# A change to a kernel

A Trainium2 kernel in raw Bass. Each change is traced through the code before it is run; then its result is given, and at the end why.

## The inputs

From the reference program:

~~~python
D_MODEL = 1024
BATCH = 1
SEQ = 512
DEPTH = 1
DEC_BATCH = 8
DEC_SEQ = 4
PAST_LEN = 256
PAGE_SIZE = 128
HEAD_DIM = 64
H_A = 4
DSA_PAIRS = ((128, 1), (512, 4), (2048, 16))
H_B_GROUP = 2
H_B = H_B_GROUP * len(DSA_PAIRS)
H_C = 6
W_A = H_A * HEAD_DIM
W_B = H_B * HEAD_DIM
W_C = H_C * HEAD_DIM
N_BRANCH = 3
MLSTM_CHUNK = 64
FORGET_BIAS = 3.0
MOBA_BLOCK = 256
MOBA_TOPK = 3
MOBA_QCHUNK = 64
REL_BUCKETS = 32
REL_MAX_DIST = 2048
D_FF = ((8 * D_MODEL + 3 * 256 - 1) // (3 * 256)) * 256
SPLIT_SIZES = (W_A, W_A, W_A, W_A, H_A, H_A, W_B, W_B, W_B, W_C, W_C, W_C, N_BRANCH * D_MODEL)
N_IN = sum(SPLIT_SIZES)
SPLIT_IDX = [int(i) for i in np.cumsum(SPLIT_SIZES)[:-1]]
EPS = 1e-6
kernel_name = 'hybrid_mlstm_dilated_moba_decoder_step'
~~~

The reference program's inputs, by name, type and shape:

~~~text
x_prompt: float32 [1, 512, 1024]
x_sample: float32 [8, 4, 1024]
state_mlstm_C: float32 [1, 8, 4, 64, 64]
state_mlstm_n: float32 [1, 8, 4, 64]
state_mlstm_m: float32 [1, 8, 4]
cache_dsa_kv1: float32 [1, 8, 128, 2, 2, 64]
cache_dsa_kv2: float32 [1, 8, 256, 2, 2, 64]
cache_dsa_kv3: float32 [1, 8, 256, 2, 2, 64]
cache_moba_k: float32 [1, 20, 128, 6, 64]
cache_moba_v: float32 [1, 20, 128, 6, 64]
page_table: int32 [8, 2]
norm_mix: float32 [1, 1024]
w_in: float32 [1, 1024, 6408]
b_if: float32 [1, 8]
mlstm_gain: float32 [1, 256]
rel_bias: float32 [32, 12]
w_br_a: float32 [1, 256, 1024]
w_br_b: float32 [1, 384, 1024]
w_br_c: float32 [1, 384, 1024]
w_out: float32 [1, 1024, 1024]
norm_ffn: float32 [1, 1024]
w_gate_up: float32 [1, 1024, 5632]
w_down: float32 [1, 2816, 1024]
norm_final: float32 [1024]
~~~

## The kernel

This version passes the check below. Parts that the changes do not touch are left out, as marked.

~~~python
from contextlib import ExitStack
import numpy as np
import concourse.bass as bass
from concourse import mybir
ALU = mybir.AluOpType
ACT = mybir.ActivationFunctionType
AXX = mybir.AxisListType.X
F32 = mybir.dt.float32
F32R = mybir.dt.float32r
P = 128
D = 1024
KD = D // P
TP, NB, TB = 512, 8, 4
TS = NB * TB
T = TP + TS
HALF = (256, T - 256)
NT = TP // P
HD = 64
# ... lines 19 to 23 left out
REV = 640
NEG = -1e30
EPS = 1e-6
SCALE = HD ** -0.5
HEADS = 12
# ... lines 29 to 46 left out
C_ID, C_CM, C_SM, C_BM, C_NM = 0, 128, 256, 288, 296
# ... lines 48 to 74 left out
        self.eng, self.sem, self.n = eng, sem, 0
# ... lines 76 to 81 left out
    def then(self, ins):
        self.do(ins)
        self.sync()
class Side:
    END = 1e9
    def __init__(self, *programs):
        self.programs = [[next(p, self.END), p] for p in programs]
    def until(self, time):
        while True:
            first = min(self.programs, key=lambda p: p[0])
            if first[0] > time:
                return
            first[0] = next(first[1], self.END)
def build(nc, I, O, X):
    with ExitStack() as ctx:
# ... lines 97 to 101 left out
        def sem(name):
            if name not in sems:
                sems[name] = ctx.enter_context(nc.semaphore(name))
            return sems[name]
        class Map:
            def __init__(self, at, size=None):
                self.at = at
                self.end = top - 64 if size is None else at + size
            def __call__(self, name, shape, dt=F32):
                n = 4 * int(np.prod(shape[1:]))
                assert self.at + n <= self.end, (name, self.at, n, self.end)
                t = nc.alloc_sbuf_tensor_at(name, shape, dt, offset=self.at)
                self.at += n + (-n % 64)
                return t
        keep = Map(low)
        con = keep("con", [P, C_W])
        ident = con[:, C_ID:C_ID + P]
        rowc = keep("rowc", [HA, R_W])
        vecs = keep("vecs", [P, 26])
        ones = keep("ones", [P, P])
        eps = keep("eps", [P, 1])
        one = keep("one", [P, 1])
# ... lines 124 to 141 left out
        a_b = a_a + 14720
        a_s = a_b + 12288
        qT = Map(a_q)("qT", [P, 8, T])
# ... lines 145 to 153 left out
        va_tok = m("va_tok", [P, NT + 1, HA, HD + 1])
# ... lines 155 to 168 left out
        ssx = m("ssx", [P, NT + 1])
# ... lines 170 to 172 left out
        rb = m("rb", [33, HEADS])
# ... lines 174 to 185 left out
        hA = m("hA", [P, NT + 1, HA, HD])
        C0n = m("C0n", [P, NB, 2, HD + 1])
        QpA = m("QpA", [P, 2, NB, TS])
# ... lines 189 to 201 left out
        m = Map(a_k + 5 * TB4, 3 * TB4)
        kws = m("kws", [TS, HA * HD])
        hsq = m("hsq", [P, (NT + 1) * HA, HD])
        zp = Map(sq_at)("zp", [P, 2, TP])
        m = Map(a_b, 12288)
# ... lines 207 to 221 stand in the diff
        m = Map(a_v)
        y_hi, y_lo = (m(n, [P, 8, T], F32R) for n in ("y_hi", "y_lo"))
        mg_hi = m("mg_hi", [P, KD, T], F32R)
        mt = m("mt", [P, 2, T])
        mg_lo = Map(a_q)("mg_lo", [P, KD, T], F32R)
        m = Map(region)
# ... lines 228 to 232 left out
        acc = ctx.enter_context(nc.psum_tensor("acc", [P, 8, 512], F32))
# ... lines 234 to 247 left out
        n_proj = len(blocks)
# ... lines 249 to 282 left out
        holder, before = {}, {}
# ... lines 284 to 336 left out
        def products(pe, side, w, x_hi, x_lo, kx=0, part=None, late=False):
# ... lines 338 to 387 left out
        def store_tok(pool, t):
            pool.wait_ge(sem("tok_done"), 2 * t + 2)
            prompt, sample = token_place(t)
# ... lines 391 to 393 left out
            if name[1] == "b":
# ... lines 395 to 399 left out
                pool.dma_start(dst, sample).then_inc(done, 16)
            else:
# ... lines 402 to 405 left out
                pool.dma_start(dst, sample).then_inc(done, 16)
# ... lines 407 to 418 left out
            widths.append(off)
# ... lines 420 to 427 stand in the diff
            return Sb[:, u % 2, 0:widths[u]] if u < ND else Sc[:, (u - ND) % 5, 0:widths[u]]
# ... lines 429 to 436 stand in the diff
            ring_count.append((ring_count[n - 4] if n >= 4 else 0) + (16 if q < 3 else 256))
        def ring_tiles(what, q):
            n = ring_order.index((what, q))
# ... lines 440 to 445 stand in the diff
        def x_pair(b):
# ... lines 447 to 452 stand in the diff
                def beside():
                    yield 2.6
                    sp.wait_ge(sem("rstd_done"), 2)
                    for h in range(HA):
                        p = par(h)
                        sp.dma_start(C0n[p:p + HD, :, h // 2, 0:HD], I["state_mlstm_C"][0, :, h].rearrange("b k v -> k b v")).then_inc(sem("st_in"), 16)
                        sp.dma_start(C0n[p:p + HD, :, h // 2, HD], I["state_mlstm_n"][0, :, h].rearrange("b k -> k b"),
                                     allow_slow_non_contiguous=True).then_inc(sem("st_in"), 16)
                    for g in range(3):
                        yield 4 + g
                        n = LW[g]
                        sp.dma_start(o_skv[g][0, :, 0:n - TB].rearrange("b w s h d -> b (w s h d)"),
                                     caches[g][0, :, TB:n].rearrange("b w s h d -> b (w s h d)")).then_inc(sem("moved_up"), 16)
# ... lines 466 to 472 stand in the diff
                        if n < 4:
                            sp.wait_ge(sem("o_mm"), len(segs))
                            sp.wait_ge(sem("new4"), 2)
                            sp.wait_ge(sem("v_stored"), 32 * 6)
                        else:
                            was, qq = ring_order[n - 4]
# ... lines 479 to 485 stand in the diff
                            src = caches[q].rearrange("o b (c p) s h d -> p (o b c) s (h d)", p=P)
                            sp.dma_start(ring[n % 4][:, 0:c, :], src[:, :, s, :]).then_inc(ring_in[n % 4], 16)
                        else:
                            cache = I["cache_moba_k"] if what == "k" else I["cache_moba_v"]
                            for m, page in enumerate(pages):
                                src = cache[0, bass.ds(page, 1)].rearrange("o p h d -> p (o h d)")
                                sp.dma_start(ring[n % 4][:, m, :], src[:, P * (q - 3):P * (q - 2)]).then_inc(ring_in[n % 4], 16)
                        if n == 3:
                            sp.wait_ge(sem("rev_out"), 16)
                            for head in range(HEADS):
# ... lines 496 to 498 left out
                                src = bass.AP(X["rev"].tensor, REV * head + TP - 1 - w,
# ... lines 500 to 502 left out
                side = Side(beside())
                sp.dma_start(con[:, C_ID:C_ID + P], X["con"][:, C_ID:C_ID + P]).then_inc(sem("con_in"), 16)
                for i in (0, 1, NT, 2, 3):
                    if i < NT:
                        sp.dma_start(x_tok[:, i, :], I["x_prompt"][0, P * i:P * (i + 1), :]).then_inc(sem(f"x_in{i}"), 16)
# ... lines 508 to 512 left out
                sp.dma_start(con[:, P:C_W], X["con"][:, P:C_W]).then_inc(sem("masks_in"), 16)
# ... lines 514 to 517 left out
                sp.dma_start(scan[:, :, :], X["scan"]).then_inc(sem("row_in"), 16)
                sp.dma_start(rowc[:, :], X["rowc"]).then_inc(sem("row_in"), 16)
                sp.dma_start(oh[:, :, :], X["oh"]).then_inc(sem("oh_in"), 16)
                sp.dma_start(rb[0:32, :], I["rel_bias"]).then_inc(sem("oh_in"), 16)
# ... lines 522 to 525 left out
                for i in range(NT + 1):
                    sp.wait_ge(sem("y_left"), i + 1)
                    sp.wait_ge(sem("y_right"), i + 1)
                    if i < NT:
                        sp.dma_start(o_yp[0, P * i:P * (i + 1), :], o_st[:, i, :]).then_inc(sem("y_stored"), 16)
                    else:
                        sp.dma_start(o_ys.rearrange("b t d -> (b t) d"), o_st[0:TS, i, :]).then_inc(sem("y_stored"), 16)
                sp.wait_ge(sem("moved_up"), 48)
                sp.wait_ge(sem("y_stored"), 16 * (NT + 1))
# ... lines 535 to 551 stand in the diff
                                        ALU.mult).then_inc(sem("xg_made"), 1)
# ... lines 553 to 563 stand in the diff
                    pool.dma_start(tab_d[2 * g:2 * g + 2, :], tab[0:2, g, :]).then_inc(sem("tab_out"), 16)
# ... lines 565 to 569 left out
                pool.dma_start(o_sm.rearrange("o b h -> (o h) b"), m_row[:, TP + TB - 1:T:TB],
# ... lines 571 to 598 left out
                bias_tiles(TTc[:, :, :], 6, sem("ttc_in"))
# ... lines 600 to 614 stand in the diff
                        st.then(nc.gpsimd.tensor_tensor(mt[:, 0, :], mt[:, 0, :], gated_part(k, c), ALU.add))
                    nc.gpsimd.nop().then_inc(sem("mg_done"), 1)
# ... lines 617 to 622 left out
            @blk.tensor
# ... lines 624 to 630 stand in the diff
                        n = P if i < NT else TS
                        pe.wait_ge(sem("diag_done"), i + 1)
                        out = acc[:, 6, P * i:P * i + n] if i < NT else acc[:, 7, 64:64 + TS]
                        nc.tensor.matmul(out, ones[0:n, :], diag[0:n, i, 0:n], start=True, stop=True).then_inc(sem("rstd_mm"), 1)
# ... lines 635 to 641 stand in the diff
                        if n >= 2:
                            pe.wait_ge(sem("tab_ev"), 2 * (n - 1))
                        heads = rb[:, 2 * (kind - 1):2 * kind] if kind else rb[:, 6:HEADS]
# ... lines 645 to 648 left out
                def turn():
                    for t, w in enumerate(turns):
# ... lines 651 to 654 left out
                        src = turned_from(t)
# ... lines 656 to 660 left out
                        nc.tensor.transpose(acc[0:TS, 2, 0:P], src[:, TP:T], ident).then_inc(sem("tok_tr"), 1)
                def mlstm():
# ... lines 663 to 770 left out
                def turn_p(n):
# ... lines 772 to 775 left out
                    src = scores_in(u)
# ... lines 777 to 789 left out
                def attention():
                    for u in range(ND + 1):
                        for c in range(3):
                            if u < ND:
                                yield unit_time(u, (1 + c) / 16)
                                scores(unit_segs[u][c])
                        for c in range(3):
                            if u >= 1:
                                yield T_DIL + u + (5, 8, 12)[c] / 16
                                turn_p(unit_segs[u - 1][c])
                                yield T_DIL + u + (7, 11, 15)[c] / 16
                                outputs(unit_segs[u - 1][c])
                    for c in range(NU - ND + 3):
                        u = ND + c
                        if u < NU:
                            yield unit_time(u, 0)
                            scores(unit_segs[u][0])
                        if 3 <= c:
                            yield unit_time(u, 0.25)
                            outputs(unit_segs[u - 3][0])
                        if 2 <= c < NU - ND + 2:
                            yield unit_time(u, 0.75)
                            turn_p(unit_segs[u - 2][0])
                def sample():
# ... lines 814 to 820 left out
                    def turn_k(n):
# ... lines 822 to 825 left out
                        tiles, done, count = ring_tiles("k", q)
# ... lines 827 to 834 left out
                    for n in range(6 * NB):
                        m, b = divmod(n, NB)
                        q = Q_ORDER[m]
                        yield T_SA + T_QK + n * D_QK
# ... lines 839 to 841 left out
                        if b == 0:
# ... lines 843 to 849 stand in the diff
                    for half in range(2):
                        ins = nc.tensor.matmul(acc[:, 6 + half, 0:HALF[half]], ones[:, :], two(ssq, half), start=True, stop=True)
                    ins.then_inc(sem("ssq_mm"), 1)
                def sample_outputs():
                    yield T_SA + T_P
                    pe.wait_ge(sem("p4"), 1)
                    for c in range(6):
                        ins = nc.tensor.transpose(acc[:, 3 + c // 4, P * (c % 4):P * (c % 4 + 1)],
                                                  S4[:, c // 2, P * (c % 2):P * (c % 2 + 1)], ident)
# ... lines 859 to 886 stand in the diff
                        ins = nc.tensor.transpose(x_bank(k, i // 2)[:, P * (i % 2):P * (i % 2 + 1)],
                                                  x_tok[:, i, P * k:P * (k + 1)], ident)
# ... lines 889 to 892 left out
                nc.tensor.transpose(acc[:, 7, 0:26], vrow[:, :], ident[0:26, 0:26]).then_inc(sem("v_tr"), 1)
# ... lines 894 to 905 left out
                side = Side(rstd_rows(), bias_rows(), turn(), mlstm(), attention(), sample(), sample_outputs(), second_norm())
# ... lines 907 to 912 left out
                def tile_split(w):
                    if w == 0:
                        return first_tile
# ... lines 916 to 922 stand in the diff
                        return lambda half, k: pe.wait_ge(sem("h2_lo_done"), k + 1)
# ... lines 924 to 957 left out
            def _(act):
                a = Steps(act, sem("act_step"))
                def rstd_rows():
                    yield 0.1
                    act.wait_ge(sem("h_lo_done"), KD + 4)
                    for b in (4, 5):
                        nc.scalar.copy(*x_pair(b)).then_inc(sem("xt_act"), 1)
                    squares(3), squares(NT)
                    nc.scalar.activation(ssx[:, :], ssx[:, :], ACT.Sqrt, bias=eps[:, :], scale=1.0 / D).then_inc(sem("std_done"), 1)
                    yield 1.3
                    act.wait_ge(sem("rstd_mm"), NT + 1)
                    nc.scalar.copy(rstd[:, 0:TP], acc[:, 6, :]).then_inc(sem("rstd_done"), 1)
                    nc.scalar.copy(rstd[:, TP:T], acc[:, 7, 64:64 + TS]).then_inc(sem("rstd_done"), 1)
                def bias_rows():
                    for n, kind in enumerate((1, 2, 3, 0)):
# ... lines 973 to 975 left out
                        nc.scalar.copy(tab[0:m, n, 0:512], acc[0:m, b, 0:512]).then_inc(sem("tab_ev"), 1)
# ... lines 977 to 983 stand in the diff
                        name, i = kinds[w]
                        if t in k_stores and k_stores.index(t) >= 2:
                            n = k_stores.index(t)
# ... lines 987 to 990 left out
                        src, ssrc = acc[:, 2, 0:TP], acc[0:TS, 2, 0:P]
                        if name == "va":
                            src = src.rearrange("p (i h d) -> p i h d", h=2, d=HD)
                            ssrc = ssrc.rearrange("p (h d) -> p h d", d=HD)
                        else:
                            src = src.rearrange("p (i c) -> p i c", c=P)
                        nc.scalar.copy(pr, src).then_inc(sem("tok_done"), 1)
                        yield w + 1 + 13 / 16
                        act.wait_ge(sem("tok_tr"), 2 * t + 2)
                        nc.scalar.copy(sa, ssrc).then_inc(sem("tok_done"), 1)
                def mlstm():
# ... lines 1002 to 1004 left out
                    nc.scalar.activation(rB[:, :], rB[:, :], ACT.Ln, bias=one[0:HA, :]).then_inc(sem("ln_done"), 1)
# ... lines 1006 to 1014 left out
                    for h in range(HA):
                        yield 4.1 + 0.2 * h
                        act.wait_ge(sem("g_mm"), h + 1)
                        nc.scalar.copy(G[:, h, :], acc[:, 4 + h, :]).then_inc(sem("g_ev"), 1)
# ... lines 1019 to 1021 left out
                    for u in range(HA * NT):
                        h, i = divmod(u, NT)
# ... lines 1024 to 1030 stand in the diff
                            nc.scalar.copy(zp[p:p + HD, h % 2, :], kT[p:p + HD, h // 2, 0:TP]).then_inc(sem("zp_in"), 1)
                        yield T_ML + h + (-0.1, 0.12, 0.24, 0.36)[i]
# ... lines 1033 to 1049 left out
                    nc.scalar.activation(rs[:, :], rs[:, :], ACT.Sqrt, bias=eps[:, :], scale=1.0 / HD).then_inc(sem("rs_std"), 1)
# ... lines 1051 to 1079 left out
                def attention():
# ... lines 1081 to 1115 left out
                def sample():
                    for n in range(6 * NB):
                        yield T_SA + T_QK + (n - 0.5) * D_QK
                        act.wait_ge(sem("kt_tr"), n + 1)
                        if n >= 2:
                            act.wait_ge(sem("qk4"), n - 1)
                        w = P * NC4[Q_ORDER[n // NB]]
# ... lines 1123 to 1143 stand in the diff
                            yield w + 1.2
                            act.wait_ge(sem("mg_done"), k + 1)
                            nc.scalar.activation(mg_hi[:, k, :], mt[:, 0, :], ACT.Copy, scale=0.5).then_inc(sem("mg_hi_done"), 1)
                    for k in range(KD):
                        yield n_merge + k + 1.03
                        act.wait_ge(acc_ev, sum_at[n_merge + k] + 2)
                        nc.scalar.activation(h_hi[:, k, :], xT[:, k, :], ACT.Copy, scale=vecs[:, 8 + k:9 + k]).then_inc(sem("h2_hi_done"), 1)
                        if k >= 2:
                            act.wait_ge(sem("ssq2_done"), k - 1)
                        nc.scalar.activation(sq[:, k % 2, :], xT[:, k, :], ACT.Square).then_inc(sem("sq2_done"), 1)
                def feed():
# ... lines 1155 to 1159 left out
                    for w in range(n_wout, n_gu):
# ... lines 1161 to 1167 left out
                        else:
                            k = 2 * j + r - 2
                            act.wait_ge(sem("s_done"), k + 1)
                            nc.scalar.copy(s_hi[:, k, :], gx[:, r - 2, :]).then_inc(sem("s_hi_done"), 1)
# ... lines 1172 to 1188 left out
                                             scale=vecs[:, k:k + 1]).then_inc(sem("h_hi_done"), 1)
                act.dma_start(vrow[0:8, :], I["norm_mix"].rearrange("o (k p) -> (o k) p", p=P)).then_inc(sem("vec_in"), 16)
# ... lines 1191 to 1201 stand in the diff
                act.wait_ge(sem("xs_tr"), 1)
                nc.scalar.copy(xT[:, :, TP:T], acc[:, 7, 0:KD * TS].rearrange("p (k n) -> p k n", n=TS)).then_inc(sem("xs_ev"), 1)
# ... lines 1204 to 1206 left out
                side = Side(rstd_rows(), bias_rows(), turn(), mlstm(), attention(), gates(), sample(), sample_softmax(), merge(), feed())
# ... lines 1208 to 1214 left out
                nc.scalar.activation(rt[:, 0:NT], acc[:, 7, 0:NT], ACT.Sqrt, bias=eps[:, :], scale=1.0 / D).then_inc(sem("rt_std"), 1)
# ... lines 1216 to 1223 left out
            def _(dve):
                v = Steps(dve, sem("dve_step"))
                def evac(w, half):
                    if w < n_proj:
                        name, i = kinds[w]
                        idx, src, ready = summed(w, half)
# ... lines 1230 to 1253 left out
                    elif w < n_merge and info[w][0] == "gate":
                        _, j, r = info[w]
                        idx, src, ready = summed(w, half)
# ... lines 1257 to 1265 left out
                    elif w < n_merge:
                        k = info[w][1]
                        g, n = gs[(k // 2) % 2], k % 2
                        for c in ((0,) if half == 0 else (1, 2)):
# ... lines 1270 to 1274 left out
                            for hf in range(2):
                                idx, src, ready = summed(w, 2 * c + hf)
# ... lines 1277 to 1281 left out
                    elif w < n_wout:
                        k = w - n_merge
                        idx, src, ready = summed(w, half)
# ... lines 1285 to 1291 left out
                    elif w < n_gu:
# ... lines 1293 to 1301 left out
                        idx, src, ready = summed(w, half)
# ... lines 1303 to 1305 left out
                        if half == 1 and r >= 2:
                            dve.wait_ge(acc_ev, idx + 1)
                            v.then(nc.vector.tensor_tensor(gx[:, r - 2, :], gx[:, r - 2, :], sg[:, r - 2, :], ALU.mult))
                            nc.vector.nop().then_inc(sem("s_done"), 1)
                    else:
# ... lines 1311 to 1314 left out
                        idx, src, ready = summed(w, half)
                        dve.wait_ge(mm_done, ready)
                        nc.vector.tensor_tensor(two(xT[:, k, :], half), src, two(xT[:, k, :], half), ALU.add).then_inc(acc_ev, 1)
# ... lines 1318 to 1326 left out
                def feed():
                    for k in range(KF):
                        yield n_wout + 4 * (k // 2) + 3 + k % 2 + 0.26
                        dve.wait_ge(sem("s_hi_done"), k + 1)
# ... lines 1331 to 1340 stand in the diff
                            yield w + 1 + (0.35 if w + 1 < n_merge else 0.1)
                            dve.wait_ge(sem("mg_hi_done"), k + 1)
                            nc.vector.scalar_tensor_tensor(mg_lo[:, k, :], mt[:, 0, :], 0.5, mg_hi[:, k, :].bitcast(F32),
                                                           ALU.mult, ALU.subtract).then_inc(sem("mg_lo_done"), 1)
                def rstd_rows():
                    yield 0.5
                    dve.wait_ge(sem("std_done"), 1)
                    v.then(nc.vector.reciprocal(ssx[:, :], ssx[:, :]))
                    for i in range(NT + 1):
                        nc.vector.tensor_scalar(diag[:, i, :], ident, ssx[:, i:i + 1], None, ALU.mult).then_inc(sem("diag_done"), 1)
                    dve.wait_ge(sem("rstd_done"), 2)
                def mlstm():
# ... lines 1353 to 1358 left out
                    nc.vector.nop().then_inc(sem("f_ready"), 1)
# ... lines 1360 to 1413 left out
                    for h in range(HA):
# ... lines 1415 to 1417 left out
                        for i in range(NT):
# ... lines 1419 to 1430 left out
                            nc.vector.tensor_tensor(PT[:, A_OFF[i]:A_OFF[i] + n], acc[:, 3 + u % 3, 0:n],
# ... lines 1432 to 1438 stand in the diff
                        v.do(nc.vector.tensor_copy(
                            bass.AP(at.tensor, at.offset, [at.ap[0], [TS + TB, NB], [1, TB]]),
                            qT[p:p + HD, h // 2, TP:T].rearrange("p (b t) -> p b t", t=TB)))
                    v.sync()
                    nc.vector.nop().then_inc(sem("qp_done"), 1)
# ... lines 1444 to 1466 left out
                    o = oA[:, :].rearrange("p (h c) -> p h c", c=HD + 1)
# ... lines 1468 to 1474 stand in the diff
                    dve.wait_ge(sem("dc_mm"), 1)
                    v.then(nc.vector.tensor_scalar(dcy[:, :, :], acc[:, 3, 0:2 * NB].rearrange("p (a b) -> p a b", b=NB), -1.0, None, ALU.mult))
                    for h in range(HA):
# ... lines 1478 to 1483 left out
                        nc.vector.nop().then_inc(sem("vb_done"), 1)
# ... lines 1485 to 1493 left out
                        nc.vector.nop().then_inc(sem("cn_done"), 1)
# ... lines 1495 to 1547 left out
                def attention():
# ... lines 1549 to 1574 left out
                def sample():
                    yield T_SA + 0.1
                    dve.wait_ge(sem("tok_done"), 2 * len(turns))
# ... lines 1578 to 1584 stand in the diff
                    v.sync()
                    nc.vector.nop().then_inc(sem("q4"), 1)
                    yield T_SA + 1.6
                    dve.wait_ge(sem("new_mm"), 1)
                    dve.wait_ge(sem("mask_in"), 16 * HEADS)
                    dve.wait_ge(sem("masks_in"), 16)
                    new = S4[:, :, 2 * P:2 * P + TS]
                    v.then(nc.vector.tensor_copy(nb4[:, :, :], S4[:, :, 2 * P:2 * P + TB]))
                    v.then(nc.vector.tensor_tensor(new, acc[:, 2, 0:3 * TS].rearrange("p (g n) -> p g n", n=TS),
                                                   con[:, C_NM:C_NM + TS].unsqueeze(1).broadcast_to([P, 3, TS]), ALU.add))
                    v.then(nc.vector.tensor_tensor(new.rearrange("p g (b t) -> p g b t", t=TB), new.rearrange("p g (b t) -> p g b t", t=TB),
                                                   nb4[:, :, :].unsqueeze(2).broadcast_to([P, 3, NB, TB]), ALU.add))
                def queries():
                    for m, q in enumerate(Q_ORDER):
# ... lines 1599 to 1605 stand in the diff
                            p = HD * h
                            c = HD * half + TS * h
                            at = Qpad[p:p + HD, half, 0, c:c + 1]
                            v.do(nc.vector.tensor_copy(
                                bass.AP(at.tensor, at.offset, [at.ap[0], [P + TB, NB], [1, TB]]),
                                qT[p:p + HD, 2 + q, TP:T].rearrange("p (b t) -> p b t", t=TB)))
# ... lines 1612 to 1627 stand in the diff
                    v.then(nc.vector.reciprocal(dn4[:, 0:3], dn4[:, 0:3]))
# ... lines 1629 to 1644 stand in the diff
                    for k in range(KD):
                        dve.wait_ge(sem("h_hi_done"), KD * half + 2 * (k // 2) + 2)
                        sl = slice(HB * half, HB * (half + 1))
                        nc.vector.scalar_tensor_tensor(h_lo[:, k, sl], x_bank(k, half), vecs[:, k:k + 1],
                                                       h_hi[:, k, sl].bitcast(F32), ALU.mult, ALU.subtract).then_inc(sem("h_lo_done"), 1)
# ... lines 1650 to 1660 left out
                nc.vector.tensor_tensor(h_lo[:, :, TP:T], xg[:, :, :], h_hi[:, :, TP:T].bitcast(F32),
                                        ALU.subtract).then_inc(sem("xs_lo"), 1)
                x_kept(2)
                x_kept(3)
# ... lines 1665 to 1671 stand in the diff
                        split_lo(dve, w + 1)
                    side.until(w + 0.5)
                    evac(w, 0)
                    side.until(w + 1)
# ... lines 1676 to 1693 left out
def kernel(**inputs):
# ... lines 1695 to 1698 left out
    arrays.update(con=wide_constants(), rowc=row_constants(), scan=scan_constants(), oh=bias_selectors())
# ... lines 1700 to 1704 left out
    aps["rev"] = nc.dram_tensor("rev", (P, HEADS * REV), F32, kind="Internal").ap()
# ... lines 1706 to 1708 left out
~~~

## The check

Each version is built for the chip and then run in the instruction-level simulator with its race detector on. The run must end, and the outputs must be finite and agree with the reference within bounds. A version can fail by a data race, a semaphore race, a deadlock, NaN or inf, wrong values, a read of memory that it has not written, or a refusal by the build. The simulator fills memory that was never written with NaN and refuses most reads of bytes that still belong to an earlier tile.

## Change 1, to the kernel above

~~~diff
--- before.py
+++ after.py
@@ -207,15 +207,13 @@
         Qpad = m("Qpad", [P, 2, NB, P])
         vn = m("vn", [TS, HEADS * HD])
         kTn = m("kTn", [P, 6, TS])
-        m = Map(a_b, 8192)
-        PT4 = m("PT4", [P, 3, 2, P])
-        PTn = m("PTn", [TS, 3, P])
         Qs = Map(a_k + 6 * TB4, 2 * TB4)("Qs", [P, 6, 2 * TS])
         ring = [Map(a_v)("ring0", [P, 16, P]), Map(a_v + 8192)("ring1", [P, 16, P]),
                 Map(a_v + 16384)("ring2", [P, 16, P]), Map(a_s)("ring3", [P, 16, P])]
         KTs = Map(a_s + 8192, 2048)("KTs", [P, 2, 256])
         m = Map(a_s + 10240)
         S4 = m("S4", [P, 3, 2 * P + TS])
+        PTn = m("PTn", [TS, 3, P])
         nb4 = m("nb4", [P, 3, TB])
         mx4 = m("mx4", [P, 4])
         dn4 = m("dn4", [P, 4])
@@ -420,8 +418,8 @@
         T_DIL, T_BLK = 18, 27
         T_ML, T_MS = 8, 12
         T_SA = 33
-        T_QK, D_QK = 0.95, 0.055
-        T_P, D_PV = 4.35, 0.17
+        T_QK, D_QK = 1.45, 0.048
+        T_SM, T_P, D_PV = 3.9, 5.05, 0.055
         def unit_time(u, part):
             return T_DIL + u + part if u < ND else T_BLK + (u - ND + part) / 4
         def scores_in(u):
@@ -429,8 +427,10 @@
         def bias_of(h, c0, w):
             return (TTb[:, h] if h < 6 else TTc[:, h - 6])[:, c0:c0 + w]
         NC4 = (1, 2, 2, 2, 2, 2)
-        Q_ORDER = (3, 0, 4, 1, 5, 2)
-        ring_order = [(what, q) for what in "kv" for q in Q_ORDER]
+        Q_ORDER = (1, 3, 0, 4, 2, 5)
+        V_ORDER = (3, 0, 1, 4, 2, 5)
+        ring_order = [("k", q) for q in Q_ORDER] + [("v", q) for q in V_ORDER]
+        pv = [(3, 0), (0, 0), (3, 1), (1, 0), (4, 0), (1, 1), (4, 1), (2, 0), (5, 0), (2, 1), (5, 1)]
         ring_in = [sem(f"ring_in{i}") for i in range(4)]
         ring_count = []
         for n, (_, q) in enumerate(ring_order):
@@ -440,6 +440,12 @@
             return ring[n % 4], ring_in[n % 4], ring_count[n]
         def gated_part(k, c):
             return mt[:, c, :] if c < 2 else sq[:, k % 2, :]
+        Y_LAST = 8
+        Y_PART = (0, 1, 2, 3, Y_LAST, 4, 5, 6, 7)
+        def y_part(t, n):
+            if n == Y_LAST:
+                return t[:, 2:8, TP:T]
+            return t[:, n, 0:T if n < 2 else TP]
         HB = HALF[0]
         def x_bank(k, half):
             return acc[:, 4 * half + k // 2, HB * (k % 2):HB * (k % 2 + 1)]
@@ -447,6 +453,8 @@
             return (xT[:, 2 * (b % 4):2 * (b % 4) + 2, HB * (b // 4):HB * (b // 4 + 1)],
                     acc[:, b, :].rearrange("p (k n) -> p k n", n=HB))
         A_OFF = (0, 512, 896, 1152)
+        SET = {name: n + 1 for n, name in enumerate(("ones", "eps", "one", "zp_even", "zp_odd", "rb", "ssx", "va", "qpa", "ha",
+                                                     "qpad", "qs", "s4"))}
         with nc.Block() as blk:
             @blk.sync
             def _(sp):
@@ -466,7 +474,7 @@
                     yield T_BLK + 1
                     pages = [sp.value_load(I["page_table"][n // 2:n // 2 + 1, n % 2:n % 2 + 1], min_val=0, max_val=19)
                              for n in range(16)]
-                    when = (0.4, 0.41, 0.42, 0.43, 1.5, 1.95, 2.4, 2.85, 3.3, 3.6, 4.75, 5.0)
+                    when = (0.4, 0.41, 0.42, 0.43, 1.95, 2.35, 2.75, 3.1, 3.5, 3.85, 5.3, 5.4)
                     for n, time in enumerate(when):
                         yield T_SA + time
                         what, q = ring_order[n]
@@ -479,7 +487,7 @@
                             if was == "k":
                                 sp.wait_ge(sem("kt_tr"), NB * (n - 3))
                             else:
-                                sp.wait_ge(sem("o4"), n - 9)
+                                sp.wait_ge(sem("pv_mm"), pv.index((qq, NC4[qq] - 1)) + 1)
                         s = "kv".index(what)
                         if q < 3:
                             c = NB * LW[q] // P
@@ -535,17 +543,16 @@
             @blk.gpsimd
             def _(pool):
                 st = Steps(pool, sem("pool_step"))
-                st.then(nc.gpsimd.memset(ones[:, :], 1.0))
-                st.then(nc.gpsimd.memset(eps[:, :], EPS))
-                st.then(nc.gpsimd.memset(one[:, :], 1.0))
-                nc.gpsimd.nop().then_inc(sem("one_set"), 1)
-                st.then(nc.gpsimd.memset(zp[HD:P, 0, :], 0.0))
-                st.then(nc.gpsimd.memset(zp[0:HD, 1, :], 0.0))
-                nc.gpsimd.nop().then_inc(sem("zp_zero"), 1)
-                nc.gpsimd.memset(rb[32:33, :], 1.0).then_inc(sem("rb_one"), 1)
-                pool.wait_ge(sem("rb_one"), 1)
-                nc.gpsimd.memset(ssx[:, :], 1.0).then_inc(sem("ssx_set"), 1)
-                pool.wait_ge(sem("ssx_set"), 1)
+                def set_to(ap, value, name):
+                    nc.gpsimd.memset(ap, value).then_inc(sem("pool_set"), 1)
+                    pool.wait_ge(sem("pool_set"), SET[name])
+                set_to(ones[:, :], 1.0, "ones")
+                set_to(eps[:, :], EPS, "eps")
+                set_to(one[:, :], 1.0, "one")
+                set_to(zp[HD:P, 0, :], 0.0, "zp_even")
+                set_to(zp[0:HD, 1, :], 0.0, "zp_odd")
+                set_to(rb[32:33, :], 1.0, "rb")
+                set_to(ssx[:, :], 1.0, "ssx")
                 pool.wait_ge(sem("vecs_done"), 1)
                 pool.wait_ge(sem("xs_ev"), 1)
                 nc.gpsimd.tensor_tensor(xg[:, :, :], xT[:, :, TP:T], vecs[:, 0:KD].unsqueeze(2).broadcast_to([P, KD, TS]),
@@ -553,11 +560,9 @@
                 pool.wait_ge(sem("xs_lo"), 1)
                 pool.wait_ge(sem("x_tr"), 8)
                 pool.wait_ge(sem("rstd_done"), 2)
-                nc.gpsimd.memset(va_tok[:, :, :, HD:HD + 1], 1.0).then_inc(sem("va_one"), 1)
-                pool.wait_ge(sem("va_one"), 1)
-                nc.gpsimd.memset(QpA[:, :, :, :], 0.0).then_inc(sem("qpa_zero"), 1)
-                pool.wait_ge(sem("qpa_zero"), 1)
-                nc.gpsimd.memset(hA[:, NT], 0.0).then_inc(sem("ha_zero"), 1)
+                set_to(va_tok[:, :, :, HD:HD + 1], 1.0, "va")
+                set_to(QpA[:, :, :, :], 0.0, "qpa")
+                set_to(hA[:, NT], 0.0, "ha")
                 pool.wait_ge(sem("tab_ev"), 8)
                 tab_d = X["tab"].rearrange("o (h u) -> (o h) u", u=REV)
                 for g in range(3):
@@ -600,15 +605,12 @@
                 for t in tb[4:]:
                     store_tok(pool, t)
                 pool.wait_ge(sem("s_used"), ND * 3)
-                st.then(nc.gpsimd.memset(Qpad[:, :, :, :], 0.0))
-                nc.gpsimd.nop().then_inc(sem("qpad_zero"), 1)
+                set_to(Qpad[:, :, :, :], 0.0, "qpad")
                 pool.wait_ge(sem("s_used"), len(segs))
                 pool.wait_ge(sem("new4"), 2)
-                st.then(nc.gpsimd.memset(Qs[:, :, :], 0.0))
-                nc.gpsimd.nop().then_inc(sem("qs_zero"), 1)
+                set_to(Qs[:, :, :], 0.0, "qs")
                 pool.wait_ge(sem("o_mm"), len(segs))
-                st.then(nc.gpsimd.memset(S4[0:HD, 0, 0:P], NEG))
-                nc.gpsimd.nop().then_inc(sem("s4_low"), 1)
+                set_to(S4[0:HD, 0, 0:P], NEG, "s4")
                 for k in range(KD):
                     for c in (1, 2):
                         pool.wait_ge(sem("gated"), 3 * k + c + 1)
@@ -624,7 +626,7 @@
             def _(pe):
                 def rstd_rows():
                     yield 1.5
-                    pe.wait_ge(sem("ssx_set"), 1)
+                    pe.wait_ge(sem("pool_set"), SET["ssx"])
                     pe.wait_ge(sem("xt_dve"), 6)
                     pe.wait_ge(sem("xt_act"), 2)
                     for i in range(NT + 1):
@@ -635,7 +637,7 @@
                 def bias_rows():
                     yield 2.1
                     pe.wait_ge(sem("oh_in"), 32)
-                    pe.wait_ge(sem("rb_one"), 1)
+                    pe.wait_ge(sem("pool_set"), SET["rb"])
                     pe.wait_ge(sem("rstd_done"), 2)
                     for n, kind in enumerate((1, 2, 3, 0)):
                         yield 2.15 + 0.25 * n
@@ -843,7 +845,8 @@
                             pe.wait_ge(sem("qpad_done"), m + 1)
                         w = P * NC4[q]
                         nc.tensor.matmul(acc[:, 3 + q % 3, 2 * P - w:2 * P], Qpad[:, q // 3, b, :], KTs[:, n % 2, 0:w],
-                                         start=m % 2 == 0 and b == 0, stop=m % 2 == 1 and b == NB - 1).then_inc(sem("qk4"), 1)
+                                         start=b == 0 and q % 3 not in [o % 3 for o in Q_ORDER[:m]],
+                                         stop=b == NB - 1 and q % 3 not in [o % 3 for o in Q_ORDER[m + 1:]]).then_inc(sem("qk4"), 1)
                 def second_norm():
                     yield n_wout + 0.6
                     pe.wait_ge(sem("ssq2_done"), KD)
@@ -859,28 +862,30 @@
                     for g in range(3):
                         ins = nc.tensor.transpose(acc[0:TS, 5, P * g:P * (g + 1)], S4[:, g, 2 * P:2 * P + TS], ident)
                     ins.then_inc(sem("pt4"), 1)
-                    yield T_SA + T_P + 0.15
+                    yield T_SA + T_P + 0.05
                     pe.wait_ge(sem("ptn_ev"), 1)
                     pe.wait_ge(sem("kt_ev"), 6 * NB)
                     for q in range(6):
-                        r = HD * (q // 3)
-                        nc.tensor.matmul(acc[:, 7, HD * q:HD * (q + 1)], vn[:, P * q:P * (q + 1)], PTn[:, q % 3, r:r + HD],
-                                         start=q == 0, stop=False, skip_group_check=True)
-                    pe.wait_ge(sem("pt4_ev"), 2)
-                    for m, q in enumerate(Q_ORDER):
+                        half, g = divmod(q, 3)
+                        nc.tensor.matmul(acc[HD * half:HD * (half + 1), 7, P * g:P * (g + 1)], PTn[:, g, HD * half:HD * (half + 1)],
+                                         vn[:, P * q:P * (q + 1)], start=g == 0, stop=False, skip_group_check=True)
+                    for j, (q, c) in enumerate(pv):
                         tiles, done, count = ring_tiles("v", q)
                         half, g = divmod(q, 3)
                         for b in range(NB):
-                            yield T_SA + T_P + 0.2 + (m + b / NB) * D_PV
+                            if b % 4 == 0:
+                                yield T_SA + T_P + 0.06 + (j + b / NB) * D_PV
                             if b == 0:
                                 pe.wait_ge(done, count)
-                            out = acc[:, 7, HD * q:HD * (q + 1)].rearrange("p (h n) -> p h n", h=2)[:, :, TB * b:TB * (b + 1)]
-                            for c in range(NC4[q]):
-                                p4 = PT4[:, g, 2 - NC4[q] + c, HD * half:HD * (half + 1)].rearrange("p (h n) -> p h n", h=2)
-                                ins = nc.tensor.matmul(out, tiles[:, NC4[q] * b + c, :], p4[:, :, TB * b:TB * (b + 1)],
-                                                       start=False, stop=m == 5 and b == NB - 1 and c == NC4[q] - 1,
-                                                       skip_group_check=True)
-                        ins.then_inc(sem("o4"), 1)
+                                pe.wait_ge(sem("pp_done"), j + 1)
+                            ins = nc.tensor.matmul(acc[:, 7, P * g:P * (g + 1)], Qpad[:, half, b, :], tiles[:, NC4[q] * b + c, :],
+                                                   start=False, stop=j == len(pv) - 1 and b == NB - 1, skip_group_check=True)
+                        ins.then_inc(sem("pv_mm"), 1)
+                    yield T_SA + T_P + 0.1 + len(pv) * D_PV
+                    pe.wait_ge(sem("ob_ev"), 1)
+                    for g in range(3):
+                        ins = nc.tensor.transpose(acc[:, 3, P * g:P * (g + 1)], S4[:, g, 0:P], ident)
+                    ins.then_inc(sem("ob_tr"), 1)
                 def x_turned(i, ks):
                     pe.wait_ge(sem(f"x_in{i}"), 16)
                     for k in ks:
@@ -916,7 +921,8 @@
                     if w == 1:
                         return lambda half, k: k or pe.wait_ge(sem("xt_dve"), 3 + half)
                     if info.get(w, ("",))[0] == "br":
-                        return lambda half, k: pe.wait_ge(sem("y_lo_done"), k + 1)
+                        return lambda half, k: pe.wait_ge(sem("y_lo_done"), Y_PART.index(Y_LAST if half and k >= 2 else k) + 1
+                                                          if k < 4 else Y_PART.index(k) + 1)
                     if w == n_merge:
                         return lambda half, k: pe.wait_ge(sem("mg_lo_done"), k + 1)
                     if w == n_wout:
@@ -977,7 +983,7 @@
                         nc.scalar.copy(tab[0:m, n, 512:REV], acc[0:m, b + 1, 0:REV - 512]).then_inc(sem("tab_ev"), 1)
                 def turn():
                     yield 4
-                    act.wait_ge(sem("va_one"), 1)
+                    act.wait_ge(sem("pool_set"), SET["va"])
                     for t, w in enumerate(turns):
                         yield w + 1 + 8 / 16
                         act.wait_ge(sem("tok_tr"), 2 * t + 1)
@@ -1024,7 +1030,7 @@
                         if i == 0:
                             yield T_ML + h - 0.3
                             act.wait_ge(acc_ev, sum_at[5])
-                            act.wait_ge(sem("zp_zero"), 1)
+                            act.wait_ge(sem("pool_set"), SET["zp_odd"])
                             if h >= 2:
                                 act.wait_ge(sem("a_s"), NT * (h - 1))
                             p = par(h)
@@ -1123,21 +1129,21 @@
                         nc.scalar.copy(KTs[:, n % 2, 0:w], acc[:, 6 + n % 2, 0:w]).then_inc(sem("kt_ev"), 1)
                 def sample_softmax():
                     for g in range(3):
-                        yield T_SA + T_P - 0.3 + 0.05 * g
+                        yield T_SA + T_SM + 0.45 + 0.05 * g
                         act.wait_ge(sem("mx4"), 1)
                         nc.scalar.activation(S4[:, g, :], S4[:, g, :], ACT.Exp, bias=mx4[:, g:g + 1],
                                              accum_out=dn4[:, g:g + 1]).then_inc(sem("e4"), 1)
-                    yield T_SA + T_P + 0.1
-                    act.wait_ge(sem("pt4"), 1)
-                    nc.scalar.copy(PT4[:, 0:2, :, :].rearrange("p g c n -> p (g c n)"), acc[:, 3, :]).then_inc(sem("pt4_ev"), 1)
+                    yield T_SA + T_P + 0.08 + len(pv) * D_PV
+                    act.wait_ge(sem("pv_mm"), len(pv))
+                    nc.scalar.copy(S4[:, :, 0:P], acc[:, 7, 0:3 * P].rearrange("p (g n) -> p g n", n=P)).then_inc(sem("ob_ev"), 1)
                 def merge():
-                    yield n_proj + 11.6
-                    act.wait_ge(sem("o4"), 6)
-                    for k in range(8):
-                        if k >= 2:
-                            yield n_proj + 11.7
+                    yield T_SA + T_P + 0.09 + len(pv) * D_PV
+                    act.wait_ge(sem("pv_mm"), len(pv))
+                    for n in Y_PART:
+                        if n == Y_LAST:
+                            yield T_SA + T_P + 0.2 + len(pv) * D_PV
                             act.wait_ge(sem("y4"), 2)
-                        nc.scalar.copy(y_hi[:, k, :], qT[:, k, :]).then_inc(sem("y_hi_done"), 1)
+                        nc.scalar.copy(y_part(y_hi, n), y_part(qT, n)).then_inc(sem("y_hi_done"), 1)
                     for w in range(n_proj, n_merge):
                         if info[w][0] == "br":
                             k = info[w][1]
@@ -1191,11 +1197,11 @@
                 act.dma_start(vrow[8:16, :], I["norm_ffn"].rearrange("o (k p) -> (o k) p", p=P)).then_inc(sem("vec_in"), 16)
                 act.dma_start(vrow[16:24, :], I["norm_final"].rearrange("(k p) -> k p", p=P)).then_inc(sem("vec_in"), 16)
                 act.dma_start(vrow[24:26, :], I["mlstm_gain"].rearrange("o (k p) -> (o k) p", p=P)).then_inc(sem("vec_in"), 16)
-                act.wait_ge(sem("one_set"), 1)
+                act.wait_ge(sem("pool_set"), SET["one"])
                 nc.scalar.activation(spare[:, :], one[:, :], ACT.Sqrt)
                 act.wait_ge(sem("v_tr"), 1)
                 nc.scalar.copy(vecs[:, :], acc[:, 7, 0:26]).then_inc(sem("vecs_done"), 1)
-                act.wait_ge(sem("ssx_set"), 1)
+                act.wait_ge(sem("pool_set"), SET["ssx"])
                 squares(0)
                 act.wait_ge(sem("vecs_done"), 1)
                 x_hi(0)
@@ -1331,10 +1337,11 @@
                         nc.vector.tensor_tensor(s_lo[:, k, :], gx[:, k % 2, :], s_hi[:, k, :].bitcast(F32),
                                                 ALU.subtract).then_inc(sem("s_lo_done"), 1)
                 def merge():
-                    for k in range(8):
-                        yield n_proj + (11.75 if k < 4 else 12.02)
-                        dve.wait_ge(sem("y_hi_done"), k + 1)
-                        nc.vector.tensor_tensor(y_lo[:, k, :], qT[:, k, :], y_hi[:, k, :].bitcast(F32), ALU.subtract).then_inc(sem("y_lo_done"), 1)
+                    for i, n in enumerate(Y_PART):
+                        yield T_SA + T_P + (0.12 if n < 2 else 0.2) + len(pv) * D_PV
+                        dve.wait_ge(sem("y_hi_done"), i + 1)
+                        nc.vector.tensor_tensor(y_part(y_lo, n), y_part(qT, n), y_part(y_hi, n).bitcast(F32),
+                                                ALU.subtract).then_inc(sem("y_lo_done"), 1)
                     for w in range(n_proj, n_merge):
                         if info[w][0] == "br":
                             k = info[w][1]
@@ -1432,7 +1439,7 @@
                                                     W[:, u % 2, 0:n], ALU.mult).then_inc(sem("pt_done"), 1)
                     yield T_MS + 0.02
                     normal_a(HA - 1)
-                    dve.wait_ge(sem("qpa_zero"), 1)
+                    dve.wait_ge(sem("pool_set"), SET["qpa"])
                     for h in range(HA):
                         p = par(h)
                         at = QpA[p:p + HD, h // 2, 0, 0:1]
@@ -1468,7 +1475,7 @@
                     v.then(nc.vector.scalar_tensor_tensor(den[0:TS, 0:HA], o[:, :, HD], -1.0, o[:, :, HD], ALU.mult, ALU.max))
                     v.then(nc.vector.tensor_tensor(den[0:TS, 0:HA], den[0:TS, 0:HA], e_m[0:TS, 16:20], ALU.max))
                     v.then(nc.vector.reciprocal(den[0:TS, 0:HA], den[0:TS, 0:HA]))
-                    dve.wait_ge(sem("ha_zero"), 1)
+                    dve.wait_ge(sem("pool_set"), SET["ha"])
                     v.then(nc.vector.tensor_tensor(hA[0:TS, NT], o[:, :, 0:HD], den[0:TS, 0:HA].unsqueeze(2).broadcast_to([TS, HA, HD]), ALU.mult))
                     nc.vector.nop().then_inc(sem("oa_read"), 1)
                     yield T_MS + 1.6
@@ -1578,7 +1585,7 @@
                     nc.vector.tensor_copy(kTn[:, :, :], kT[:, 2:8, TP:T]).then_inc(sem("new4"), 1)
                     nc.vector.tensor_copy(vn[:, :], v_tok[0:TS, NT, :]).then_inc(sem("new4"), 1)
                     yield T_SA + 0.4
-                    dve.wait_ge(sem("qs_zero"), 1)
+                    dve.wait_ge(sem("pool_set"), SET["qs"])
                     for h in range(2):
                         p = HD * h
                         v.do(nc.vector.tensor_copy(Qs[p:p + HD, :, TS * h:TS * (h + 1)], qT[p:p + HD, 2:8, TP:T]))
@@ -1599,7 +1606,7 @@
                         yield T_SA + 0.5 + (0.02 * m if m < 2 else m * NB * D_QK + 0.1)
                         half = q // 3
                         if m == 0:
-                            dve.wait_ge(sem("qpad_zero"), 1)
+                            dve.wait_ge(sem("pool_set"), SET["qpad"])
                         if m >= 2:
                             dve.wait_ge(sem("qk4"), NB * (m - 1))
                         for h in range(2):
@@ -1612,16 +1619,16 @@
                         v.sync()
                         nc.vector.nop().then_inc(sem("qpad_done"), 1)
                 def sample_softmax():
-                    yield T_SA + T_P - 0.6
+                    yield T_SA + T_SM
                     dve.wait_ge(sem("qk4"), 6 * NB)
-                    dve.wait_ge(sem("s4_low"), 1)
+                    dve.wait_ge(sem("pool_set"), SET["s4"])
                     v.then(nc.vector.tensor_tensor(S4[:, :, 0:2 * P], acc[:, 3:6, 0:2 * P], S4[:, :, 0:2 * P], ALU.add))
                     v.then(nc.vector.tensor_reduce(mx4[:, 0:3], S4[:, :, :], AXX, ALU.max))
                     v.then(nc.vector.tensor_reduce(mx4[0:HD, 3:4], mx4[0:HD, 0:3], AXX, ALU.max))
                     v.then(nc.vector.tensor_copy(mx4[0:HD, 0:3], mx4[0:HD, 3:4].broadcast_to([HD, 3])))
                     v.then(nc.vector.tensor_scalar(mx4[:, 0:3], mx4[:, 0:3], -1.0, None, ALU.mult))
                     nc.vector.nop().then_inc(sem("mx4"), 1)
-                    yield T_SA + T_P - 0.1
+                    yield T_SA + T_SM + 0.7
                     dve.wait_ge(sem("e4"), 3)
                     v.then(nc.vector.tensor_reduce(dn4[0:HD, 3:4], dn4[0:HD, 0:3], AXX, ALU.add))
                     v.then(nc.vector.tensor_copy(dn4[0:HD, 0:3], dn4[0:HD, 3:4].broadcast_to([HD, 3])))
@@ -1629,16 +1636,26 @@
                     nc.vector.tensor_tensor(S4[:, :, :], S4[:, :, :], dn4[:, 0:3].unsqueeze(2).broadcast_to([P, 3, 2 * P + TS]),
                                             ALU.mult).then_inc(sem("p4"), 1)
                 def sample_collect():
-                    yield T_SA + T_P + 0.1
+                    yield T_SA + T_P + 0.03
                     dve.wait_ge(sem("pt4"), 1)
                     nc.vector.tensor_copy(PTn[:, :, :].rearrange("p g n -> p (g n)"), acc[0:TS, 5, 0:3 * P]).then_inc(sem("ptn_ev"), 1)
-                    nc.vector.tensor_copy(PT4[:, 2, :, :].rearrange("p c n -> p (c n)"), acc[:, 4, 0:2 * P]).then_inc(sem("pt4_ev"), 1)
-                    yield T_SA + T_P + 0.25 + 6 * D_PV
-                    dve.wait_ge(sem("o4"), 6)
+                    for j, (q, c) in enumerate(pv):
+                        yield T_SA + T_P + 0.05 + (j - 1) * D_PV
+                        half, g = divmod(q, 3)
+                        if j >= 2:
+                            dve.wait_ge(sem("pv_mm"), j - 1)
+                        t = 2 * g + 2 - NC4[q] + c
+                        src = acc[:, 3 + t // 4, P * (t % 4) + HD * half:P * (t % 4) + HD * (half + 1)]
+                        at = Qpad[:, half, 0, HD * half:HD * half + 1]
+                        nc.vector.tensor_copy(bass.AP(at.tensor, at.offset, [at.ap[0], [TS, 2], [P + TB, NB], [1, TB]]),
+                                              src.rearrange("p (h b t) -> p h b t", h=2, t=TB)).then_inc(sem("pp_done"), 1)
+                def sample_back():
+                    yield T_SA + T_P + 0.15 + len(pv) * D_PV
+                    dve.wait_ge(sem("ob_tr"), 1)
                     for h in range(2):
                         p = HD * h
-                        nc.vector.tensor_copy(qT[p:p + HD, 2:8, TP:T],
-                                              acc[p:p + HD, 7, 0:6 * HD].rearrange("p (q n) -> p q n", n=HD)[:, :, TS * h:TS * (h + 1)]
+                        src = acc[p:p + HD, 3, 0:3 * P].rearrange("p (g f h n) -> p h f g n", f=2, h=2, n=TS)[:, h]
+                        nc.vector.tensor_copy(qT[p:p + HD, 2:8, TP:T].rearrange("p (f g) n -> p f g n", f=2), src
                                               ).then_inc(sem("y4"), 1)
                 dve.wait_ge(sem("vecs_done"), 1)
                 def x_lo(half):
@@ -1665,7 +1682,7 @@
                 x_lo(1)
                 x_kept(6)
                 x_kept(7)
-                side = Side(rstd_rows(), mlstm(), attention(), sample(), queries(), sample_softmax(), sample_collect(), merge(), feed())
+                side = Side(rstd_rows(), mlstm(), attention(), sample(), queries(), sample_softmax(), sample_collect(), sample_back(), merge(), feed())
                 for w in range(n_all):
                     side.until(w + 0.25)
                     if w + 1 < n_all:
~~~

### Trace

1. Hunks in order.
 - Map: `PT4` goes, and `PTn` moves behind `S4`.
 - Times `T_QK`, `D_QK`, `T_SM`, `T_P`, `D_PV` change.
 - `Q_ORDER` and `ring_order` change, `V_ORDER` and `pv` are new; `Y_PART` and `y_part` split y into nine parts; `SET` numbers the memsets.
 - SP: new `when`, and a `pv_mm` wait for ring reuse.
 - Pool: every memset increments `pool_set`.
 - PE: `pool_set` waits, new start/stop for QK, PV with `Qpad` stationary into bank 7, transposes back into bank 3, a new br wait.
 - ACT: `pool_set` waits, `ob_ev` copy, y_hi by parts.
 - DVE: y_lo by parts, `pool_set` waits, `pp_done` copies, `sample_back`.

2. `pool_set`. Calls in Pool order are ones, eps, one, zp_even, zp_odd, rb, ssx, va, qpa, ha, qpad, qs, s4, giving 1 to 13, as in `SET`. Pool waits after each, so value n means memsets 1..n have finished. ACT's zp wait asks for `SET["zp_odd"]`=5, which covers both halves. Each removed wait has a replacement at or above its memset. Closed.

3. QK groups. Order is q=1,3,0,4,2,5; bank 3+q%3 gives 4,3,3,4,5,5. Starts fall at m=0 (bank 4), m=1 (bank 3) and m=4 (bank 5). Stops fall at m=2, 3 and 5. Does q=0, which writes only columns 128:256, leave a gap in bank 3? No: q=3 comes first with w=256 and M=128. Halves alternate 0,1,0,1,0,1, so `qk4 >= NB*(m-1)` still frees the right half of `Qpad`.

4. Ring. V loads n=6..11 hold q=3,0,1,4,2,5. n=6 waits `kt_tr` 24, n=9 waits 48. n=10 replaces v3: `pv.index((3,1))+1`=3. n=11 replaces v0: `pv.index((0,0))+1`=2. v2 is first needed at j=7 and v5 at j=8, so neither wait depends on its own load. Counts add 16 or 256 per slot by q, in the new order. Closed.

5. PV operands. `pp` j=0 (q=3,c=0): t=0, source bank 3 columns 64:128, into `Qpad[:,1,b,64+32h+4b+t]`. Those are exactly the columns that `queries` filled, now written on all 128 partitions; the rest stays zero from the memset. j=1 (q=0): t=1, columns 128:192. Last (5,1): t=5, bank 4 columns 192:256. Shapes are [128,2,8,4] on both sides. Each matmul has K=128, M=128, N=128 and adds zero on rows of other batches and the other half.

6. Can `pp` j overwrite what PE still reads? For j>=2 it waits `pv_mm >= j-1`, so step j-1 may be running. The halves of `pv` are 1,0,1,0,1,0,1,0,1,0,1, so step j-1 reads the other half. The first two copies follow `qk4 >= 48`. No overlap.

7. Bank 7 bits. q=0 starts on partitions 0:64, q=3 on 64:128. The Trainium skill's PSUM page says `first_mm` clears the bank only on written quadrants, so the second start spares the first group. q=1,2,4,5 find clear bits and overwrite other columns. All PV matmuls then add. Bank 7's earlier `KTs` source is released by `kt_ev` 48.

8. Return path. ACT waits `pv_mm` 11, then writes `S4[:,:,0:P]`; PE's earlier reads of S4 precede `pt4`. PE waits `ob_ev`, then transposes into bank 3, which DVE's eleven `pp` copies have left. `sample_back` reads (g f h n) = 3·2·2·32 = 384 columns, picks h, and stores q=3f+g. Rows hold batch and token in qT's order. Values are right.

9. y parts. Indices: part 0→1, 1→2, 2→3, 3→4, LAST→5, 4→6. Half 1 with k=2,3 waits for 5; k>=4 waits at least 6. Part LAST on ACT follows `y4` 2. y_hi and y_lo overlie the rings and follow `pv_mm` 11. Could a br product reach bank 3 before `sample_back` reads it? DVE computes y_lo parts 0 and 1 (time 38.775) before `sample_back` (38.805), so the k<2 products are released earlier; all later parts stand behind it on DVE's queue. Which bank the k<2 groups take is in left-out lines.

10. PV interleaving. DVE copy j stands at 38.045+0.055j, PE step j at 38.11+0.055j. Before DVE's evac at 38.5 stands copy 8, needing step 6 (38.44, second part 38.4675), which needs copy 6. Then ACT `ob_ev` 38.735, y_hi 38.745, PE transposes 38.755, DVE y_lo 38.775, `sample_back` 38.805, ACT LAST 38.855. Each wait looks back.

11. QK interleaving. `queries` still yields at `m * NB * D_QK + 0.1` from 33.5, though `T_QK` rose. m=2: DVE at 34.368 waits `qk4` 8, PE's n=7 at 34.786. m=3: 34.752 against 35.17. m=4: 35.136 against 35.554. m=5: 35.52 against 35.938. So DVE blocks 0.42 tile ahead of PE. Is there a cycle? At m=2, DVE has not reached `evac(34, 0)`, while PE must get into the second half of tile 34, which does not obviously need that evacuation. At m=3, `evac(34, 1)` is held while PE must enter tile 35's first half. A cycle through PE needs a bank that the held evacuation frees; one through ACT needs a gate activation of tile 34 placed before the K copy of n=15 at 35.146. Both schedules are in left-out lines, so this stays a stall with a possible cycle.

12. Space. `PTn` adds 3·128·4=1536 bytes behind `S4`, moving `nb4`, `mx4`, `dn4`. The limit `top` is left out, so no total can be formed. No printed line still uses `PT4`.

13. Weighing. No printed line gives a certain fault. The riskiest new access is the rewriting of `Qpad` during PV, closed by the alternating halves of `pv` with `dve.wait_ge(sem("pv_mm"), j - 1)`. The leading doubt is a deadlock from the early `queries` waits, then a bank race between br products and `sample_back`. A pass is the likelier forecast.

Verdict before the run: it passes the check (chance of passing: 70 in 100).

### Result

The version passed the check. It also gave the right result on a Trainium2 chip.

## Why change 1 passed

A near version failed with a data race:

~~~text
RaceCondition: Single-core race (core 0)
WRITE(ring2_126) without proper synchronization with prior op READ(ring2_126) which is PE instruction #2574, but this WRITE is only synchronized with PE instructions through #2562. The current op is SDMA packets on HWDGE queue of SP (qSPDynamicHW) engines 0,1,2,3,4,5,6,7,8,9,10,11,12,13,14,15 (#147 on engine 0).
Prior Instruction I-4329 :  PE Matmult wait:S[pp_done]>=3 out=[dt.float32@acc_set+3584:[[4096, 128], [1, 128]]] in=[dt.float32@ring2_126_set+128:[[2048, 128], [1, 128]], dt.float32@Qpad_120_set+1024:[[2048, 128], [1, 128]]] start_tensor_calc=False stop_tensor_calc=False tile_size=(128, 128) tile_position=(0, 0) 
[cut]
~~~

From that version to this one:

~~~diff
--- before.py
+++ after.py
@@ -488,5 +488,5 @@
                                 sp.wait_ge(sem("kt_tr"), NB * (n - 3))
                             else:
-                                sp.wait_ge(sem("o4"), 2)
+                                sp.wait_ge(sem("pv_mm"), pv.index((qq, NC4[qq] - 1)) + 1)
                         s = "kv".index(what)
                         if q < 3:
@@ -882,6 +882,4 @@
                                                    start=False, stop=j == len(pv) - 1 and b == NB - 1, skip_group_check=True)
                         ins.then_inc(sem("pv_mm"), 1)
-                        if c == NC4[q] - 1:
-                            nc.tensor.nop().then_inc(sem("o4"), 1)
                     yield T_SA + T_P + 0.1 + len(pv) * D_PV
                     pe.wait_ge(sem("ob_ev"), 1)
@@ -1141,5 +1139,5 @@
                 def merge():
                     yield T_SA + T_P + 0.09 + len(pv) * D_PV
-                    act.wait_ge(sem("o4"), 6)
+                    act.wait_ge(sem("pv_mm"), len(pv))
                     for n in Y_PART:
                         if n == Y_LAST:
~~~

The easiest place to break is the reuse of the rings during PV. Slot 2 holds v3 (n=6) and is reloaded with v2 (n=10) while PE works. SP now waits with `sp.wait_ge(sem("pv_mm"), pv.index((qq, NC4[qq] - 1)) + 1)`, which is 3 for v3 and 2 for v0. The increment is `ins.then_inc(sem("pv_mm"), 1)`, attached to the last matmul of each step.

The near version waited `sem("o4")` at 2, raised by `nc.tensor.nop().then_inc(sem("o4"), 1)` after steps with `c == NC4[q] - 1`. Its count was right: (0,0) gives 1 and (3,1) gives 2, the last step that reads v3. Its carrier was wrong. The Trainium skill's PSUM page says a nop runs on the sequencer, which waits only until earlier instructions are dispatched, so its increment is no completion signal.

The message agrees. PE #2574 carries `wait:S[pp_done]>=3` and reads `ring2_126_set+128`, so it is the b=0 matmul of (3,1). The DMA on SP's queue is ordered only through #2562. The message does not say which load writes; by the code it is n=10. The deciding rule comes from the skill page, and the message shows the checker applying it.

The trace in hindsight. The forecast was right. Step 4 decided the ring: waits of 3 and 2 for v3 and v0, recounted and correct. It did not ask which instruction carries the `pv_mm` increment, the point on which the near version failed. Step 6 closed the `Qpad` rewriting by the alternating halves, also correct. Steps 9 and 11 rested on left-out bank and gate lines. The pass settles both doubts for the simulated run: the early `queries` waits form no cycle, and no race arises between the br products and `sample_back`. The space total left open in step 12 fits.

To carry over. When a change moves the release of a DMA buffer to another semaphore, check both the count and the instruction that carries the increment: on TensorE put it on the last matmul that reads the buffer, on a later one, or on a drain, since a trailing nop with no wait or drain between signals dispatch only.
